# A change to a kernel

A Trainium2 kernel in raw Bass. Each change is traced through the code before it is run; then its result is given, and at the end why.

## The inputs

From the reference program:

~~~python
D_MODEL = 1024
BATCH = 1
SEQ = 512
DEPTH = 2
CHUNK = 64
Q_BLOCK = 128
N_A_LAYERS = DEPTH // 2
N_B_LAYERS = DEPTH - N_A_LAYERS
RWKV_HEAD = 64
RWKV_HEADS = D_MODEL // RWKV_HEAD
DECAY_LORA = 64
ICLR_LORA = 64
GATE_LORA = 160
LNX_EPS = 64e-5
MLA_HEADS = 16
QK_NOPE = 64
QK_ROPE = 32
V_HEAD = 64
Q_LORA = 384
KV_LORA = 256
ROPE_THETA = 10000.0
NEG_INF = -1e30
D_FF = 2816
CONV_W = 3
NORM_EPS = 1e-6
DEPTH_2 = 1
POOL_WIDTH = 512
POOL_WINDOWS = (2, 4, 8, 16)
N_POOL_GROUPS = len(POOL_WINDOWS)
POOL_GROUP = POOL_WIDTH // N_POOL_GROUPS
N_Q_HEADS = 8
N_KV_HEADS = 2
HEAD_DIM = 64
Q_GROUP = N_Q_HEADS // N_KV_HEADS
Q_WIDTH = N_Q_HEADS * HEAD_DIM
KV_WIDTH = N_KV_HEADS * HEAD_DIM
WINDOW = 128
BLOCK = 128
N_BRANCHES = 2
IN_WIDTH = POOL_WIDTH + Q_WIDTH + 2 * KV_WIDTH + N_BRANCHES * D_MODEL
D_FF_2 = ((8 * D_MODEL + 3 * 256 - 1) // (3 * 256)) * 256
EPS = 1e-6
_drawn_inputs = setup_inputs
def setup_inputs(seed=0):
    out = dict(first_inputs(seed))
    for name, value in second_inputs(seed + 1).items():
        if name != "x":
            out[name + "_2"] = value
    return out
def setup_inputs(seed=0):
    import zlib
    import numpy as np
    out = dict(_drawn_inputs(seed))
    spreads = {}
    factors = {'ffn_conv_b': 6.281,
     'a_w1': 8.0,
     'a_w2': 8.0,
     'norm_mix_2': 4.552,
     'pool_scale_2': 5.578,
     'sink_2': 64.0,
     'norm_ffn_2': 2.993}
    for name, (base, spread) in spreads.items():
        noise = np.random.default_rng([zlib.crc32(name.encode()), seed]).standard_normal(out[name].shape)
        drawn = base * np.exp(spread * noise) if base else spread * noise
        out[name] = __import__('jax').numpy.asarray(drawn.astype(out[name].dtype))
    for name, factor in factors.items():
        out[name] = (out[name] * factor).astype(out[name].dtype)
    return out
~~~

## The kernel

This version passes the check below. Parts that the changes do not touch are left out, as marked.

~~~python
from contextlib import ExitStack
import numpy as np
import concourse.bass as bass
from concourse import mybir
F32 = mybir.dt.float32
F32R = mybir.dt.float32r
ALU = mybir.AluOpType
ACT = mybir.ActivationFunctionType
AX = mybir.AxisListType
P = 128
T = 512
D = 1024
DT = D // P
TT = T // P
HEAD = 64
# ... lines 16 to 20 left out
SLOTS = 4
# ... lines 22 to 32 left out
PAD = 8
# ... lines 34 to 49 left out
TILE_VECS = ("w0", "a0", "k_k", "k_a", "r_k")
Y_BANKS = (3, 2)
V_BANK = 5
# ... lines 53 to 59 stand in the diff
def step(j, name, steps=PREP_STEPS):
    return j * len(steps) + (steps.index(name) + 1)
HEAD_TILES = (2, 3, 3)
HEAD_STEPS = [(u, k) for u in range(3 * PAIRS) for k in range(HEAD_TILES[u % 3])]
FILL_FIRST = 13
FILL_BLOCKS = {1: 3, 3: 2, 5: 3}
KL = ("k", "k", "k", "w1", "k", "k", "k", "a1", "k", "k", "g1", "g1")
KL_MIXES = {-1: ("w1", 0, 3), 0: ("w1", 3, 6), 1: ("w1", 6, 8), 3: ("a1", 0, 3), 4: ("a1", 3, 6), 5: ("a1", 6, 8),
# ... lines 68 to 83 left out
ORDER = [p[0] for p in PHASES]
UNITS = {p[0]: p[1] for p in PHASES}
# ... lines 86 to 89 left out
FLAT = [(name, u) for name in ORDER for u in range(UNITS[name])]
# ... lines 91 to 98 left out
START = starts()
FOLLOWS = dict(zip(ORDER, ORDER[1:] + ["end"]))
NORM_AT = {}
# ... lines 102 to 105 left out
    NORM_AT[_name] = (_i, _first, _n)
    _first += _n
SUMMED = ("n_wo", "n_f0out", "n_ow", "n_f1out", "n_f2", "n_final")
ON_POOL = 6
SQ_USED_AT, _first = {}, 0
for _name, (_, _, _n) in NORM_AT.items():
    SQ_USED_AT[_name] = _first
    _first += 0 if _name in SUMMED else _n - 1
NORMED_AT, _first = {}, 0
for _name, _n in (("f0", 8), ("kv", 8), ("q", 8), ("ckv", 2), ("cq", 3), ("f1", 8), ("in", 8), ("f2", 8)):
    NORMED_AT[_name] = (_first, _n)
# ... lines 117 to 124 left out
MIXES = {"r": (0, 0, "b"), "k": (1, 1, "a"), "w1": (2, 3, "b"), "a1": (3, 4, "b"), "g1": (4, 5, "b")}
# ... lines 126 to 137 left out
    return next(g for g in range(STEPS2) if fill2_before(g + 1) > at)
# ... lines 139 to 143 left out
HALF = T // 2
PART = (slice(0, HALF), slice(HALF, T))
GUESTS = 3
SPLIT_FROM = 4
BOUNDS = [("f0dn2", "n_f0out", "kvd", "n_mla", "kv", "f0", ("norm_g", 24)),
          ("o_w", "n_ow", "f1gu0", "n_f1", "f1", "o_w", ("norm_g", 40)),
          ("f1dn2", "n_f1out", "in", "n_in", "in", "f1", ("norm_g", 56)),
          ("f2dn2", "n_final", None, None, None, None, None)]
BOUND_AT = {row[0]: b for b, row in enumerate(BOUNDS)}
GUEST_UNITS = {(row[2], u): u for row in BOUNDS if row[2] for u in range(GUESTS)}
AFTER_GUEST = {("qd", u) for u in range(GUESTS)} | {(name, SLOTS + u) for name in ("f1gu0", "in") for u in range(GUESTS)}
def part_bank(u, h):
# ... lines 156 to 161 stand in the diff
FIRST_AHEAD = ((), (4,), (), (5,))
def over_units(eng, name, body, ahead=None, peel=0, wide=False):
    n, first = UNITS[name], START[name]
    def one(i, r):
        if ahead is not None and wide and isinstance(i, int) and i == 0:
# ... lines 167 to 192 left out
def ahead_of(ahead, g):
    name, u = FLAT[g]
    ahead(name, u // SLOTS, u % SLOTS, START[name][u % SLOTS] + u // SLOTS)
# ... lines 196 to 198 left out
def build(nc, dram, out_d):
    with ExitStack() as ctx:
# ... lines 201 to 207 left out
        ROW = T * 4
# ... lines 209 to 211 left out
        opnd = {n: (at(f"{n}_hi", [P, DT, T], o, F32R), at(f"{n}_lo", [P, DT, T], o + 8 * ROW, F32R))
                for n, o in (("a", A0), ("b", B0), ("c", R0))}
        raw = [at(f"w_raw{s}", [P, 8, P], W0 + 4096 * s) for s in range(SLOTS)]
        w_hi = [at(f"w_hi{s}", [P, 8, P], W0 + 16384 + 4096 * s, F32R) for s in range(SLOTS)]
        w_lo = [at(f"w_lo{s}", [P, 8, P], W0 + 32768 + 4096 * s, F32R) for s in range(SLOTS)]
# ... lines 217 to 225 left out
        sq = [at(f"sq{i}", [P, T], SQ0 + ROW * i) for i in range(2)]
# ... lines 227 to 229 left out
        rstd = at("rstd", [P, T], RSTD0)
# ... lines 231 to 234 left out
        sq_sum = gconv
        def const(name, rows=slice(0, P), lo=0, hi=None):
            a, n = CONST[name] if name in CONST else LATE[name]
            return (consts if name in CONST else late)[rows, a + lo:a + (n if hi is None else hi)]
# ... lines 239 to 252 left out
        def scratch(rows, name, shape=(P, T)):
            half = int(np.prod(shape[1:])) * 4 <= ROW // 2
# ... lines 255 to 283 left out
        down_kv, down_q = at("down_kv", [P, 2, T], M0), at("down_q", [P, 3, T], A0)
# ... lines 285 to 310 left out
        bank = [ctx.enter_context(nc.psum_tensor(f"bank{b}", [P, T], F32)) for b in range(8)]
        def signals(text):
            return [ctx.enter_context(nc.semaphore(n)) for n in text.split()]
        w_loaded, w_high, w_split, unit_done, bank_free = (
            [ctx.enter_context(nc.semaphore(f"{n}{s}")) for s in range(SLOTS)]
            for n in ("w_loaded", "w_high", "w_split", "unit_done", "bank_free"))
        (const_loaded, x_loaded, x_back, sq_ready, sq_used, sum_ready, std_ready, rstd_ready, omu_ready) = signals(
            "const_loaded x_loaded x_back sq_ready sq_used sum_ready std_ready rstd_ready omu_ready")
        pool_summed, tables_loaded = signals("pool_summed tables_loaded")
        (resid_tmp, x_ready, normed_tmp, normed_high, normed_low, h_ready, out_ready, out_stored) = signals(
            "resid_tmp x_ready normed_tmp normed_high normed_low h_ready out_ready out_stored")
# ... lines 322 to 350 left out
        half_done, half_out, half_sq, half_summed, half_sum = scored, h_ready, mix_high, rdec_ready, z_done
        half_std, half_rstd, half_tmp, half_x, half_high, half_low = v_based, v_mixed, mix_tmp, kdec_ready, mix_base, mix_low
        counted = {half_done: 8 * DT, half_out: DT + 1, half_sq: 5 * DT, half_summed: DT, half_sum: 2 * LEVELS * DT,
                   half_std: DT, half_rstd: DT, half_tmp: 5 * DT, half_x: DT, half_high: 5 * DT, half_low: 5 * DT}
        def half(signal, n):
            return signal, counted[signal] + n
# ... lines 357 to 462 left out
        def _(pool):
# ... lines 464 to 481 left out
            split = {row[1]: b for b, row in enumerate(BOUNDS)}
            def add_square(n, name, j, h=None):
                first = NORM_AT[name][1]
                if h == 0:
                    b = split[name]
                    pool.wait_ge(*half(half_sq, sq_count(b, j)))
# ... lines 488 to 504 stand in the diff
                        add_square(n, name, j)
                    continue
                for j in range(1, SPLIT_FROM):
                    add_square(n, name, j)
# ... lines 509 to 514 stand in the diff
                n = tiles_of(name, i, r)
                act.wait_ge(w_loaded[r], (c + 1) * 16)
                u = SLOTS * i + r
                guest = isinstance(i, int) and (name, u) in GUEST_UNITS
                if not guest:
                    act.wait_ge(unit_done[r], c - int(isinstance(i, int) and (name, u) in AFTER_GUEST))
                dst = g_hi[u] if guest else w_hi[r]
                act.activation(dst[:, 0:n, :], raw[r][:, 0:n, :], ACT.Copy).then_inc(w_high[r], 1)
            def square(name, source, j):
                i, first, n = NORM_AT[name]
                if j >= 2 and name in SUMMED:
                    act.wait_ge(pool_summed, SUMMED.index(name) * (ON_POOL - 1) + max(j - 2, 1))
# ... lines 527 to 536 left out
            def norm(name, source, ready):
                for j in range(NORM_AT[name][2]):
                    ready(j)
                    square(name, source, j)
                root_mean(name)
            def root_table():
                act.activation(table_of[:, :], const("eps"), ACT.Sqrt)
            def gained(name, j):
                vecs_at, first = LATE_NORM[name]
                act.activation(opnd["b" if name == "q" else "a"][0][:, j, :], x[:, j, :], ACT.Copy,
                               scale=vec(vecs_at, first + j))\
                    .then_inc(normed_high, 1)
            def late_norm(name, tag, ready):
                for j in range(DT):
                    ready(j)
                    gained(tag, j)
                    square(name, lambda j: x[:, j, :], j)
                root_mean(name)
            def square_part(b, name, source, j, h):
# ... lines 556 to 562 stand in the diff
                    act.wait_ge(pool_summed, SUMMED.index(name) * (ON_POOL - 1) + j - 2)
                act.activation(sq[(first + j) % 2][:, PART[h]], source(j)[:, PART[h]], ACT.Square)\
                    .then_inc(sq_ready if h else half_sq, 1)
# ... lines 566 to 572 stand in the diff
                    act.wait_ge(rstd_ready, i)
                act.activation(std[:, PART[h]], bank[6 - h if before else 7][:, PART[h]], ACT.Sqrt, scale=1.0 / (n * P),
                               bias=const("eps")).then_inc(std_ready if h else half_std, 1)
            def gained_part(b, tag, j, h):
                vecs_at, first = LATE_NORM[tag]
                act.wait_ge(*((x_ready, RESID_AT[BOUNDS[b][5]] + j + 1) if h else half(half_x, DT * b + j + 1)))
                act.activation(opnd["a"][0][:, j, PART[h]], x[:, j, PART[h]], ACT.Copy, scale=vec(vecs_at, first + j))\
                    .then_inc(normed_high if h else half_high, 1)
# ... lines 581 to 590 stand in the diff
                    r, c = u % SLOTS, START[phase][u % SLOTS] + u // SLOTS
                    if read is not None:
                        act.wait_ge(*((unit_done[r], c + 1) if h else half(half_done, half_count(b, u))))
                        read(u, PART[h], part_bank(u, h)).then_inc(bank_free[r] if h else half_out, 1)
                    act.wait_ge(*((bank_free[r], c + 1) if h else half(half_out, half_count(b, u))))
                    square_part(b, post, source, u, h)
                for u in range(SPLIT_FROM):
                    r, c = u % SLOTS, START[phase][u % SLOTS] + u // SLOTS
                    ahead_of(high, FLAT.index((phase, u + LEAD)))
                    if read is not None:
                        act.wait_ge(unit_done[r], c + 1)
# ... lines 602 to 618 left out
                for j in range(DT):
# ... lines 620 to 625 left out
                    elif j == 5:
                        ahead_of(high, FLAT.index((then, 0)) + 3)
                for j in range(DT):
                    gained_part(b, tag, j, 1)
# ... lines 630 to 635 stand in the diff
                    if read is not None:
                        act.wait_ge(unit_done[r], c + 1)
                        read(i, r).then_inc(bank_free[r], 1)
                    act.wait_ge(bank_free[r], c + 1)
                    square(name, source, SLOTS * i + r)
# ... lines 641 to 648 left out
            def normed(name, dst):
                first, n = NORMED_AT[name]
                for j in range(n):
                    act.wait_ge(normed_tmp, SCALED_AT[name] + j + 1)
                    act.activation(dst[0][:, j, :], tmp[j % 2][:, :], ACT.Copy).then_inc(normed_high, 1)
# ... lines 654 to 658 left out
            def mix_high_of(phase, j, par):
                q, _, dst = MIXES[phase]
# ... lines 661 to 694 left out
            def mix_group(at_unit):
                if at_unit not in KL_MIXES:
                    return
                phase, lo, hi = KL_MIXES[at_unit]
# ... lines 699 to 703 left out
            def read_kl(i, r, c):
# ... lines 705 to 709 left out
                else:
                    rows, dst, kind = {3: (slice(0, 64), lora_wa, ACT.Tanh), 7: (slice(64, P), lora_wa, ACT.Copy),
# ... lines 712 to 748 left out
            def natural_copy(q, n):
                b, dst = ((0, a_nat), (1, b_nat), (2, k_nat), (3, v_nat))[n]
# ... lines 751 to 848 left out
            def ffn(tag):
                for p, kt in enumerate(PARTS):
                    hidden = HIDDEN_AT[tag] + sum(PARTS[:p])
                    def gate_up(i, r, c):
# ... lines 853 to 865 left out
                        else:
# ... lines 867 to 871 left out
                            act.activation(tile(opnd["b"][0], 2 * i + r // 2), tmp[(r // 2) % 2][:, :], ACT.Copy)\
                                .then_inc(hid_high, 1)
                    wide = tag != "f2" and p == 0
                    over_units(act, f"{tag}gu{p}", gate_up, high, peel=int(wide), wide=wide)
                    if p < len(PARTS) - 1:
# ... lines 877 to 889 stand in the diff
            normed("ckv", ckv)
            norm("n_cq", lambda j: down_q[:, j, :], lambda j: act.wait_ge(bank_free[j], START["qd"][j] + 1))
            def read_v(n):
                for e, c in enumerate(V_ORDER):
                    act.wait_ge(*((vt_done, n * (TT - 1) + e + 1) if e < TT - 1 else (unit_done[n], START["vt"][n] + 1)))
# ... lines 895 to 1030 left out
        def _(dve):
            def low(name, i, r, c):
# ... lines 1033 to 1041 left out
            def root(name, dst=rstd):
                i = NORM_AT[name][0]
                dve.wait_ge(std_ready, i + 1)
                dve.reciprocal(dst[:, :], std[:, :]).then_inc(rstd_ready, 1)
                dve.wait_ge(rstd_ready, i + 1)
            def gained_low(name, j):
                vecs_at, first = LATE_NORM[name]
                dve.wait_ge(normed_high, NORMED_AT[name][0] + j + 1)
                hi, lo = opnd["b" if name == "q" else "a"]
                dve.scalar_tensor_tensor(lo[:, j, :], x[:, j, :], vec(vecs_at, first + j),
                                         hi[:, j, :].bitcast(F32), ALU.mult, ALU.subtract)\
                    .then_inc(normed_low, 1)
            def reciprocal_part(b, name, h, before=False):
                i = NORM_AT[name][0]
# ... lines 1056 to 1062 stand in the diff
                def out_part(u, h):
                    r, c = u % SLOTS, START[phase][u % SLOTS] + u // SLOTS
                    if add:
                        dve.wait_ge(*((unit_done[r], c + 1) if h else half(half_done, half_count(b, u))))
                        dve.tensor_tensor(dst[:, u, PART[h]], dst[:, u, PART[h]], bank[part_bank(u, h)][:, PART[h]], ALU.add)\
                            .then_inc(bank_free[r] if h else half_out, 1)
                def scaled(j, h):
                    at_h = PART[h]
                    if j >= 2:
                        dve.wait_ge(*((x_ready, RESID_AT[resid] + j - 1) if h else half(half_x, DT * b + j - 1)))
                    dve.scalar_tensor_tensor(tmp[j % 2][:, at_h], m[:, j, at_h], vec(gain[0], gain[1] + j), rstd[:, at_h],
                                             ALU.mult, ALU.mult).then_inc(resid_tmp if h else half_tmp, 1)
                def added(j, h):
                    at_h = PART[h]
# ... lines 1077 to 1079 left out
                def low_part(j, h):
                    at_h = PART[h]
# ... lines 1082 to 1139 left out
                for j in range(DT):
                    if j + 2 < DT:
                        scaled(j + 2, 1)
                    low_part(j, 1)
                    if j + 2 < DT:
# ... lines 1145 to 1150 stand in the diff
                    k = RESID_AT[name] + j
                    dve.scalar_tensor_tensor(tmp[j % 2][:, :], m[:, j, :], vec(gain[0], gain[1] + j), rstd[:, :],
                                             ALU.mult, ALU.mult).then_inc(resid_tmp, 1)
                    dve.wait_ge(resid_tmp, k + 1)
                    dve.tensor_tensor(x[:, j, :], x[:, j, :], tmp[j % 2][:, :], ALU.add).then_inc(x_ready, 1)
# ... lines 1156 to 1159 left out
            def normed(name, src, gain, dst, factor=rstd):
                first, n = NORMED_AT[name]
                def scale(j):
                    dve.scalar_tensor_tensor(tmp[j % 2][:, :], src(j), vec(gain[0], gain[1] + j), factor[:, :],
                                             ALU.mult, ALU.mult).then_inc(normed_tmp, 1)
                if first:
                    dve.wait_ge(normed_low, first)
                scale(0)
                for j in range(n):
                    if j + 1 < n:
                        if j >= 1:
                            dve.wait_ge(normed_low, first + j)
                        scale(j + 1)
                    dve.wait_ge(normed_high, first + j + 1)
                    dve.tensor_tensor(dst[1][:, j, :], tmp[j % 2][:, :], dst[0][:, j, :].bitcast(F32),
                                      ALU.subtract).then_inc(normed_low, 1)
# ... lines 1176 to 1180 left out
            def mix_low_of(phase, j, par):
                q, _, dst = MIXES[phase]
# ... lines 1183 to 1225 left out
            def mix_group(at_unit):
                if at_unit not in KL_MIXES:
                    return
                phase, lo, hi = KL_MIXES[at_unit]
# ... lines 1230 to 1348 left out
            def core(j, ahead=True):
# ... lines 1350 to 1402 left out
                half = const("ident_half").unsqueeze(1).broadcast_to([P, TT, HEAD])
# ... lines 1404 to 1457 left out
            for u in range(SLOTS, UNITS["w_o"] + LEAD + 1):
                ahead_of(low, WO + u)
            root("n_wo")
            dve.wait_ge(x_back, 16 * (DT // 2 + 1))
# ... lines 1462 to 1467 stand in the diff
                    def gate_up(i, r, c):
                        h = 2 * i + (hidden + r // 2)
                        if r % 2 == 0:
                            dve.wait_ge(unit_done[r], c + 1)
# ... lines 1472 to 1500 left out
                    def read_down_proj(i, r, c):
                        t = SLOTS * i + r
                        dst = tile(x if tag == "f2" else m, t)
                        dve.wait_ge(unit_done[r], c + 1)
                        if p == 0 and tag != "f2":
                            dve.tensor_copy(dst, bank[r][:, :]).then_inc(bank_free[r], 1)
# ... lines 1507 to 1509 left out
                    wide = tag != "f2" and p == 0
                    over_units(dve, f"{tag}gu{p}", gate_up, low, peel=int(wide), wide=wide)
                    if p:
                        wait_evacuated(dve, f"{tag}dn{p - 1}")
# ... lines 1514 to 1539 stand in the diff
                dve.tensor_tensor(rope_a[BOTTOM, :], b[TOP, :], const("cossin", TOP), ALU.mult).then_inc(rope_term, 1)
                return dve.tensor_tensor(rope_b[BOTTOM, 0:T], b[BOTTOM, :], const("cossin", BOTTOM), ALU.mult)
            def shared_keys():
                dve.wait_ge(bank_free[2], START["kvd"][2] + 1)
# ... lines 1544 to 1546 left out
                for e in range(2):
                    for p in range(2):
                        dve.tensor_tensor(kf[e][p][NOPE:QK, :], rope_a[NOPE:QK, :], rope_b[NOPE:QK, 0:T], ALU.add)\
                            .then_inc(shared_rows, 1)
            root("n_ckv", rstd_kv)
            normed("ckv", lambda j: down_kv[:, j, :], ("kv_a_norm", 0), ckv, rstd_kv)
# ... lines 1553 to 1559 stand in the diff
                    ahead_of(low, FLAT.index(("heads", 0)) + u)
            root("n_cq")
            for p in range(2):
# ... lines 1563 to 1637 left out
            def pool_deviation(g):
# ... lines 1639 to 1642 left out
                while k < w:
                    dst = win[pool_steps[0] % 2]
# ... lines 1645 to 1658 left out
            def pooling(i, r, c):
                u = SLOTS * i + r
                dve.wait_ge(unit_done[r], c + 1)
                if u < 6:
                    dst = z2[:, u, PAD:PAD + T] if u < 4 else (k2, v2)[u - 4][:, :]
# ... lines 1664 to 1761 left out
        def _(pe):
            def dense(name, operand, ready=None, then=None, norm_of=None, wide=None, inside=None, count=WIDE):
                def body(i, r, c):
                    hi, lo = operand(r)
                    kt = KS[name][r]
                    if wide is not None and isinstance(i, int) and SLOTS * i + r < count:
                        if r == 0 and (name, 0) in GUEST_UNITS:
                            wide_halves(name, (hi, lo))
                        elif r == 0:
                            wide_start(name, (hi, lo), ready, wide or None, count)
                        return
                    pe.wait_ge(w_split[r], c + 1)
                    pe.wait_ge(bank_free[r], c)
                    for k in range(kt):
                        if inside is not None and isinstance(i, int) and i == 0:
                            inside(r, k)
                        if ready is not None and r == 0:
                            ready(r, k)
                        for n, (w, a) in enumerate(((w_hi, hi), (w_lo, hi), (w_hi, lo))):
                            mm = pe.matmul(bank[r][:, :], w[r][:, k, :], a[:, k, :],
                                           start=(k == 0 and n == 0), stop=(k == kt - 1 and n == 2))
                    mm.then_inc(unit_done[r], 1)
                    if then is not None:
                        then(i, r)
                    if norm_of is not None and SLOTS * i + r:
                        sum_squares(norm_of, SLOTS * i + r - 1)
                if name in BOUND_AT:
                    dense_halves(name, operand(0), ready, body)
                elif norm_of is None:
                    over_units(pe, name, body, peel=int(UNITS[name] > SLOTS and name not in STRAIGHT and (wide is not None or inside is not None)))
                else:
                    for u in range(UNITS[name]):
                        body(u // SLOTS, u % SLOTS, START[name][u % SLOTS] + u // SLOTS)
                    sum_squares(norm_of, UNITS[name] - 1)
            def dense_halves(name, operand, ready, body):
# ... lines 1797 to 1801 left out
                for h in range(2):
                    for u in range(SPLIT_FROM, DT):
# ... lines 1804 to 1809 left out
                        elif u == DT - 1:
                            pe.wait_ge(*half(half_out, half_count(b, u)))
# ... lines 1812 to 1815 left out
                        mm.then_inc(unit_done[r] if h else half_done, 1)
                if BOUNDS[b][2] is None:
                    sum_part(b, post, 1)
            def sum_part(b, name, h):
# ... lines 1820 to 1826 stand in the diff
                for j in range(ON_POOL - 1, n):
                    if j >= ON_POOL:
                        pe.wait_ge(*((sq_ready, first + j + 1) if h else half(half_sq, sq_count(b, j))))
                    source = sq_sum if j < ON_POOL else sq[(first + j) % 2]
# ... lines 1831 to 1845 stand in the diff
                hi, lo = operand
                for u in range(GUESTS):
                    pe.wait_ge(w_split[u], START[name][u] + 1)
                    pe.wait_ge(bank_free[u], START[name][u])
                for h in range(2):
# ... lines 1851 to 1857 stand in the diff
                                mm = pe.matmul(bank[u][:, PART[h]], w[u][:, k, :], a[:, k, PART[h]],
                                               start=(k == 0 and n == 0), stop=(k == DT - 1 and n == 2))
                            if h and k == DT - 1:
                                mm.then_inc(unit_done[u], 1)
            def wide_start(name, operand, ready, norm, count):
                hi, lo = operand
                for u in range(count):
                    pe.wait_ge(w_split[u], START[name][u] + 1)
                    pe.wait_ge(bank_free[u], START[name][u])
# ... lines 1867 to 1876 left out
            def sum_squares(name, j):
# ... lines 1878 to 1887 left out
                source = sq_sum if name in SUMMED and j == j0 else sq[(first + j) % 2]
# ... lines 1889 to 1893 left out
            def norm(name):
                for j in range(NORM_AT[name][2]):
                    sum_squares(name, j)
            def normed(name):
                return lambda r, k: pe.wait_ge(normed_low, NORMED_AT[name][0] + k + 1)
# ... lines 1899 to 1921 left out
            HP = [slice(0, HEAD), slice(HEAD, P)]
# ... lines 1923 to 2015 left out
            def core(j, ahead=True):
# ... lines 2017 to 2076 left out
                for c in range(TT):
                    for h in range(2):
                        for p in range(2):
                            dst = bank[1 - h][HP[p], :].rearrange("p (two c n) -> p two c n", two=2, c=TT)
# ... lines 2081 to 2108 left out
                for ch in range(1, NCH):
                    if ch > 1:
                        pe.wait_ge(state_ready, j * (NCH - 2) + (ch - 1))
                    before = gain if ch == 1 else states
                    at_ch = 0 if ch == 1 else ch
                    if ch < NCH - 1:
# ... lines 2115 to 2120 left out
                        if j + 2 < DT:
                            half = (ch - 1) % 2 * (T // 2)
# ... lines 2123 to 2163 left out
            sum_squares("n_wo", 7)
            def ffn(tag):
                for p, kt in enumerate(PARTS):
# ... lines 2167 to 2173 stand in the diff
                    dense(f"{tag}dn{p}", lambda r: opnd["b"], hidden_low,
# ... lines 2175 to 2181 stand in the diff
                pe.wait_ge(normed_low, NORMED_AT["ckv"][0] + 2)
                for e, tok in enumerate(V_ORDER):
# ... lines 2184 to 2191 stand in the diff
                                           w[r][:, TT * k:TT * (k + 1), :].rearrange("p g n -> p (g n)"),
                                           start=(k == 0 and first == 0), stop=(k == 1 and first == 2))
                    mm.then_inc(vt_done if e < TT - 1 else unit_done[r], 1)
# ... lines 2195 to 2198 left out
            def fill(step):
# ... lines 2200 to 2206 left out
                if k == 0:
                    pe.wait_ge(w_split[r], c + 1)
                    if u >= 2:
                        before, n = head_unit(u - 2)
# ... lines 2211 to 2265 left out
            for g in range(8 * PAIRS):
# ... lines 2267 to 2270 left out
                before = FILL_FIRST + 8 * i + sum(n for at_t, n in FILL_BLOCKS.items() if at_t < t)
# ... lines 2272 to 2281 left out
            def beside_in(i, r):
                u = SLOTS * i + r
                if u == 7:
                    pe.wait_ge(bank_free[1], START["in"][1] + 2)
# ... lines 2286 to 2288 left out
                if 5 <= u < 9:
                    g = u - 5
                    if g == 0:
                        pe.wait_ge(pool_loaded, 16)
                    pe.wait_ge(pool_dev, g + 1)
                    if g >= 2:
# ... lines 2295 to 2301 stand in the diff
                    r, c = unit2(v)
                    hi, lo = opnd["a"] if v < 8 else yp
                    if k == 0:
                        if v == 8:
                            pe.wait_ge(pool_low, 4)
                        pe.wait_ge(w_split[r], c + 1)
                        if v >= 2:
                            before, n = unit2(v - 2)
                            pe.wait_ge(bank_free[before], n + 1)
# ... lines 2311 to 2373 left out
def constants():
# ... lines 2375 to 2403 left out
    count = []
# ... lines 2405 to 2447 left out
        first = 0
# ... lines 2449 to 2494 left out
~~~

## The check

Each version is built for the chip and then run in the instruction-level simulator with its race detector on. The run must end, and the outputs must be finite and agree with the reference within bounds. A version can fail by a data race, a semaphore race, a deadlock, NaN or inf, wrong values, a read of memory that it has not written, or a refusal by the build. The simulator fills memory that was never written with NaN and refuses most reads of bytes that still belong to an earlier tile.

## Change 1, to the kernel above

~~~diff
--- before.py
+++ after.py
@@ -53,7 +53,8 @@
 LOADS = 9
 WO_BANK = (5, 6, 0, 1, 2, 3, 4, 5)
 V_EARLY = 3
-V_ORDER = (3, 0, 1, 2)
+QD_BANK = (3, 4, 0)
+V_ORDER = (2, 1, 3, 0)
 FIRST_V = ((1, 0), (1, 2), (0, 2))
 SCORES = ((0, 0), (0, 1), (1, 0), (1, 1), (1, 2), (0, 2), (1, 3), (0, 3))
 SCORE_PAIRS = (((0, 0),), ((0, 1),), ((1, 0),), ((1, 1),), ((1, 2), (0, 2)), ((1, 3), (0, 3)))
@@ -156,6 +157,7 @@
     return (4, 5, 6, 3)[u - SPLIT_FROM] if h else u % SLOTS
 def half_count(b, u):
     return SPLIT_FROM * b + u - SPLIT_FROM + 1
+SUMS = ON_POOL - SPLIT_FROM + DT - 1
 def sq_count(b, n):
     return (DT + SPLIT_FROM) * b + n - SPLIT_FROM + 1
 WIDE = 2
@@ -488,17 +490,28 @@
                     if j == SPLIT_FROM:
                         pool.wait_ge(pool_summed, n * (ON_POOL - 1) + j - 1)
                     else:
-                        pool.wait_ge(*half(half_summed, 2 * b + j - SPLIT_FROM))
+                        pool.wait_ge(*half(half_summed, SUMS * b + j - SPLIT_FROM))
                 else:
                     pool.wait_ge(sq_ready, first + j + 1)
                     if j > 1:
                         pool.wait_ge(pool_summed, n * (ON_POOL - 1) + j - 1)
-                    elif n:
-                        pool.wait_ge(sum_ready, NORM_AT[SUMMED[n - 1]][0] + 1)
+                    else:
+                        pool.wait_ge(sum_ready, NORM_AT[name][0])
                 at_h = slice(0, T) if h is None else PART[h]
                 before = sq[first % 2] if j == 1 else sq_sum
                 pool.tensor_tensor(sq_sum[:, at_h], before[:, at_h], sq[(first + j) % 2][:, at_h], ALU.add)\
                     .then_inc(pool_summed if h != 0 else half_summed, 1)
+            def add_x_square(b, name, j, h):
+                first = NORM_AT[name][1]
+                at_h = PART[h]
+                pool.wait_ge(*((sq_ready, first + j + 1) if h else half(half_sq, sq_count(b, DT + j))))
+                if j == 1:
+                    pool.wait_ge(*((std_ready, NORM_AT[name][0]) if h else half(half_std, 2 * b + 1)))
+                else:
+                    pool.wait_ge(*((sq_used, SQ_USED_AT[name] + j - 1) if h else half(half_summed, SUMS * b + 1 + j)))
+                before = sq[first % 2] if j == 1 else sq_sum
+                pool.tensor_tensor(sq_sum[:, at_h], before[:, at_h], sq[(first + j) % 2][:, at_h], ALU.add)\
+                    .then_inc(sq_used if h else half_summed, 1)
             for n, name in enumerate(SUMMED):
                 if name not in split:
                     for j in range(1, ON_POOL):
@@ -509,6 +522,11 @@
                 for h in range(2):
                     for j in range(SPLIT_FROM, ON_POOL):
                         add_square(n, name, j, h)
+                b = split[name]
+                if BOUNDS[b][2]:
+                    for h in range(2):
+                        for j in range(1, DT):
+                            add_x_square(b, BOUNDS[b][3], j, h)
         @block.scalar
         def _(act):
             def high(name, i, r, c):
@@ -556,7 +574,7 @@
                 _, first, _ = NORM_AT[name]
                 if j >= ON_POOL:
                     if h == 0:
-                        act.wait_ge(*half(half_summed, 2 * b + j - ON_POOL + 1))
+                        act.wait_ge(*half(half_summed, SUMS * b + j - ON_POOL + 1))
                     else:
                         act.wait_ge(pool_summed, SUMMED.index(name) * (ON_POOL - 1) + j - 2)
                 else:
@@ -566,7 +584,7 @@
             def root_part(b, name, h, before=False):
                 i, first, n = NORM_AT[name]
                 if h == 0:
-                    act.wait_ge(*half(half_sum, (DT + 1) * b + (DT + 1 if before else 1)))
+                    act.wait_ge(*half(half_sum, 2 * b + 1 + int(before)))
                     act.wait_ge(*(half(half_rstd, 2 * b + 1) if before else (rstd_ready, i)))
                 else:
                     act.wait_ge(sum_ready, i + 1)
@@ -581,10 +599,11 @@
             def square_x(b, name, j, h):
                 _, first, _ = NORM_AT[name]
                 if j >= 2:
-                    act.wait_ge(*((sq_used, SQ_USED_AT[name] + j - 1) if h else half(half_sum, (DT + 1) * b + 1 + j - 1)))
+                    used = max(j - 2, 1)
+                    act.wait_ge(*((sq_used, SQ_USED_AT[name] + used) if h else half(half_summed, SUMS * b + 2 + used)))
                 act.activation(sq[(first + j) % 2][:, PART[h]], x[:, j, PART[h]], ACT.Square)\
                     .then_inc(sq_ready if h else half_sq, 1)
-            def token_halves(phase, source, read=None):
+            def token_halves(phase, source, read=None, aside=None):
                 b = BOUND_AT[phase]
                 _, post, then, pre, tag, _, _ = BOUNDS[b]
                 def out_part(u, h):
@@ -630,6 +649,8 @@
                     square_x(b, pre, j, 1)
                     if j == 1:
                         root_part(b, pre, 0, True)
+                if aside is not None:
+                    aside()
                 root_part(b, pre, 1, True)
             def square_units(phase, name, source, read=None, tag=None, then=None):
                 def body(i, r, c):
@@ -877,13 +898,15 @@
                         over_units(act, f"{tag}dn{p}", lambda i, r, c: None, high)
             ffn("f0")
             root_table()
-            token_halves("f0dn2", lambda j: m[:, j, :])
-            for j in range(DT):
-                if j == 6:
-                    act.wait_ge(unit_done[2], START["kvd"][2] + 1)
-                gained("q", j)
-            for u in (1, 2):
-                ahead_of(high, FLAT.index(("qd", 0)) + u)
+            def first_queries():
+                for j in range(DT):
+                    if j == 3:
+                        ahead_of(high, FLAT.index(("qd", 1)))
+                    elif j == 6:
+                        act.wait_ge(unit_done[2], START["kvd"][2] + 1)
+                    gained("q", j)
+            token_halves("f0dn2", lambda j: m[:, j, :], aside=first_queries)
+            ahead_of(high, FLAT.index(("qd", 2)))
             norm("n_ckv", lambda j: down_kv[:, j, :], lambda j: act.wait_ge(bank_free[j], START["kvd"][j] + 1))
             for u in (3, 4):
                 ahead_of(high, FLAT.index(("qd", 0)) + u)
@@ -1056,7 +1079,7 @@
                 dve.wait_ge(*((std_ready, i + 1) if h else half(half_std, 2 * b + 1 + int(before))))
                 dve.reciprocal(rstd[:, PART[h]], std[:, PART[h]]).then_inc(rstd_ready if h else half_rstd, 1)
                 dve.wait_ge(*((rstd_ready, i + 1) if h else half(half_rstd, 2 * b + 1 + int(before))))
-            def token_halves(phase, add=True):
+            def token_halves(phase, add=True, aside=None):
                 b = BOUND_AT[phase]
                 _, post, then, pre, tag, resid, gain = BOUNDS[b]
                 dst = m if tag else x
@@ -1145,6 +1168,8 @@
                         added(j + 2, 1)
                     if j == 3:
                         reciprocal_part(b, pre, 0, True)
+                if aside is not None:
+                    aside()
                 reciprocal_part(b, pre, 1, True)
             def residual(name, gain, tag=None):
                 for j in range(DT):
@@ -1462,6 +1487,11 @@
             residual("w_o", ("norm_g", 8), "f0")
             ahead_of(low, FLAT.index(("f0gu0", 0)) + 3)
             root("n_f0")
+            def first_queries():
+                for j in range(DT):
+                    if j == 3:
+                        ahead_of(low, FLAT.index(("qd", 1)))
+                    gained_low("q", j)
             def ffn(tag):
                 for p, kt in enumerate(PARTS):
                     hidden = HIDDEN_AT[tag] + sum(PARTS[:p])
@@ -1514,26 +1544,21 @@
                     if p < len(PARTS) - 1:
                         over_units(dve, f"{tag}dn{p}", read_down_proj, low)
                     else:
-                        token_halves(f"{tag}dn{p}")
+                        token_halves(f"{tag}dn{p}", aside=first_queries if tag == "f0" else None)
             def x_tile(j):
                 return x[:, j, :]
             dve.memset(gpad[:, 0:2], 0.0).then_inc(zeroed, 1)
             dve.wait_ge(zeroed, 2)
             ffn("f0")
-            for j in range(2):
-                gained_low("q", j)
             dve.wait_ge(const_loaded, 16 * LOADS)
-            def read_down(name, dst, r):
+            def read_down(name, dst, r, b):
                 dve.wait_ge(unit_done[r], START[name][r] + 1)
-                dve.tensor_tensor(dst[:, r, :], bank[r][:, :], rstd[:, :], ALU.mult).then_inc(bank_free[r], 1)
+                dve.tensor_tensor(dst[:, r, :], bank[b][:, :], rstd[:, :], ALU.mult).then_inc(bank_free[r], 1)
             for r in range(2):
-                read_down("kvd", down_kv, r)
-            for j in range(2, DT):
-                gained_low("q", j)
+                read_down("kvd", down_kv, r, r)
             dve.wait_ge(unit_done[2], START["kvd"][2] + 1)
             dve.tensor_tensor(k_rope[:, :], bank[2][:, :], rstd[:, :], ALU.mult).then_inc(bank_free[2], 1)
-            for u in (1, 2):
-                ahead_of(low, FLAT.index(("qd", 0)) + u)
+            ahead_of(low, FLAT.index(("qd", 2)))
             rope_a, rope_b = gconv, gpad
             TOP, BOTTOM = slice(0, HEAD), slice(HEAD, P)
             def rotate(b):
@@ -1553,7 +1578,7 @@
             for u in (3, 4):
                 ahead_of(low, FLAT.index(("qd", 0)) + u)
             for r in range(3):
-                read_down("qd", down_q, r)
+                read_down("qd", down_q, r, QD_BANK[r])
             shared_keys()
             def head_low(u):
                 if u < 3 * PAIRS + LEAD:
@@ -1820,7 +1845,7 @@
                 i, first, n = NORM_AT[name]
                 if h == 0:
                     pe.wait_ge(std_ready, i)
-                    pe.wait_ge(*half(half_summed, 2 * b + 2))
+                    pe.wait_ge(*half(half_summed, SUMS * b + 2))
                 else:
                     pe.wait_ge(*half(half_std, 2 * b + 1))
                     pe.wait_ge(pool_summed, (SUMMED.index(name) + 1) * (ON_POOL - 1))
@@ -1831,15 +1856,17 @@
                     mm = pe.matmul(bank[7][:, PART[h]], const("ones"), source[:, PART[h]], start=(j == ON_POOL - 1),
                                    stop=(j == n - 1))
                 mm.then_inc(sum_ready if h else half_sum, 1)
-            def sum_x(b, name, k, h):
-                i, first, n = NORM_AT[name]
-                pe.wait_ge(*((sq_ready, first + k + 1) if h else half(half_sq, sq_count(b, DT + k))))
-                mm = pe.matmul(bank[6 - h][:, PART[h]], const("ones"), sq[(first + k) % 2][:, PART[h]], start=(k == 0),
-                               stop=(k == n - 1))
-                if k < n - 1:
-                    mm.then_inc(sq_used if h else half_sum, 1)
-                else:
-                    mm.then_inc(sum_ready if h else half_sum, 1)
+            def sum_x(b, name, h):
+                n = NORM_AT[name][2]
+                pe.wait_ge(*((sq_used, SQ_USED_AT[name] + n - 1) if h else half(half_summed, SUMS * (b + 1))))
+                pe.matmul(bank[6 - h][:, PART[h]], const("ones"), sq_sum[:, PART[h]], start=True, stop=True)\
+                    .then_inc(sum_ready if h else half_sum, 1)
+            def sum_inside(name, unit):
+                b = next(n for n, row in enumerate(BOUNDS) if row[2] == name)
+                def inside(r, k):
+                    if (r, k) == (unit, 2):
+                        sum_x(b, BOUNDS[b][3], 1)
+                return inside
             def wide_halves(name, operand):
                 b = next(n for n, row in enumerate(BOUNDS) if row[2] == name)
                 _, post, _, pre, tag, _, _ = BOUNDS[b]
@@ -1851,7 +1878,8 @@
                     for k in range(DT):
                         if (h, k) == (0, 2):
                             sum_part(b, post, 1)
-                        sum_x(b, pre, k, h)
+                        elif (h, k) == (1, 2):
+                            sum_x(b, pre, 0)
                         pe.wait_ge(*((normed_low, NORMED_AT[tag][0] + k + 1) if h else half(half_low, DT * b + k + 1)))
                         for u in range(GUESTS):
                             for n, (w, a) in enumerate(((g_hi, hi), (g_lo, hi), (g_hi, lo))):
@@ -2167,7 +2195,8 @@
                     hidden = HIDDEN_AT[tag] + sum(PARTS[:p])
                     dense(f"{tag}gu{p}", lambda r: opnd["a"], normed(tag),
                           wide={"f0": "n_f0", "f1": "n_f1"}.get(tag) if p == 0 else None,
-                          count=GUESTS if tag == "f1" else WIDE)
+                          count=GUESTS if tag == "f1" else WIDE,
+                          inside=sum_inside("f1gu0", 3) if (tag, p) == ("f1", 0) else None)
                     def hidden_low(r, k):
                         s = 1 + 2 * (k % 2)
                         pe.wait_ge(bank_free[s], START[f"{tag}gu{p}"][s] + k // 2 + 1)
@@ -2175,7 +2204,20 @@
                           norm_of={"f0": "n_f0out", "f1": "n_f1out", "f2": "n_final"}[tag] if p == len(PARTS) - 1 else None)
             ffn("f0")
             dense("kvd", lambda r: opnd["a"], normed("kv"), wide="n_mla", count=GUESTS)
-            dense("qd", lambda r: opnd["b"], normed("q"), lambda i, r: norm("n_ckv") if r == 0 else None)
+            for u in range(3):
+                c = START["qd"][u]
+                pe.wait_ge(w_split[u], c + 1)
+                pe.wait_ge(*((bank_free[0], c) if u == 2 else (bank_free[3 - 2 * u], START["qd"][3 - 2 * u])))
+                for k in range(DT):
+                    if (u, k) == (0, 3):
+                        sum_x(0, "n_mla", 1)
+                    elif (u, k) == (1, 6):
+                        norm("n_ckv")
+                    pe.wait_ge(normed_low, NORMED_AT["q"][0] + k + 1)
+                    for n, (w, a) in enumerate(((w_hi, opnd["b"][0]), (w_lo, opnd["b"][0]), (w_hi, opnd["b"][1]))):
+                        mm = pe.matmul(bank[QD_BANK[u]][:, :], w[u][:, k, :], a[:, k, :], start=(k == 0 and n == 0),
+                                       stop=(k == DT - 1 and n == 2))
+                mm.then_inc(unit_done[u], 1)
             def values(n):
                 r, c = n, START["vt"][n]
                 pe.wait_ge(w_split[r], c + 1)
@@ -2184,8 +2226,9 @@
                     if n:
                         pe.wait_ge(vt_free if e < TT - 1 else bank_free[0],
                                    e + 1 if e < TT - 1 else START["vt"][0] + 1)
-                    elif tok < 3:
-                        pe.wait_ge(bank_free[tok], START["vt"][tok])
+                    else:
+                        pe.wait_ge(*((bank_free[tok], START["qd"][tok]) if tok in (1, 2) else
+                                     (bank_free[QD_BANK.index(tok)], START["vt"][QD_BANK.index(tok)])))
                     for k in range(2):
                         for first, (w, a) in enumerate(((w_hi, ckv[0]), (w_lo, ckv[0]), (w_hi, ckv[1]))):
                             mm = pe.matmul(bank[tok][:, :], a[:, k, cols(tok)],
@@ -2295,7 +2338,7 @@
                         pe.wait_ge(pool_tmp, g - 1)
                     pe.matmul(bank[4 + 2 * (g % 2)][:, :], pool_w[:, g, :], dev2[:, :], start=True, stop=True)\
                         .then_inc(pool_done, 1)
-            dense("in", lambda r: opnd["a"], normed("in"), beside_in, wide="n_in", count=GUESTS)
+            dense("in", lambda r: opnd["a"], normed("in"), beside_in, wide="n_in", count=GUESTS, inside=sum_inside("in", 3))
             def fill2(g):
                 for v, k in FILL2[fill2_before(g):fill2_before(g + 1)]:
                     name, u = UNITS2[v]
~~~

### Trace

1. Hunks in order.
- Constants: `QD_BANK = (3, 4, 0)`, `V_ORDER = (2, 1, 3, 0)`, `SUMS = 6-4+8-1 = 9`.
- Pool: `add_square` rebased from 2b to 9b, and its j = 1 wait becomes `sum_ready >= NORM_AT[name][0]`. New `add_x_square` (`sq`, `sq_sum`, `half_summed`, `sq_used`) runs for boundaries 0 to 2.
- ScalarE: `square_part`, `root_part` and `square_x` waits rebased; `aside` inserted before the last `root_part`; q operand work moved into it.
- VectorE: the same `aside`; `read_down` takes a bank.
- TensorE: `sum_x` becomes one matmul on `sq_sum`, at (1,2) of `wide_halves` for half 0, and inside qd unit 0, f1gu0 unit 3 or in unit 3 for half 1. The qd loop is written out; first-pass V waits change.

2. Count on `half_summed`. Per boundary, Pool increments for half 0 at j=4,5 and then at j=1..7, which makes 9. The last boundary has `None` and adds 2. At b=1: first x add gives 12, and `add_x_square` j=2 waits 9+1+2=12; j=7 waits 17 and makes 18; `sum_x` waits `SUMS * (b + 1)` = 18. `sum_part` waits 11, the count after the post adds. All agree.

3. Is `sq` overwritten too early? `square_x` j=2 overwrites square 0, and j=3 overwrites square 1; both are read by add 1. `used = max(j - 2, 1)` gives 1 and 1, so the wait is 9b+3. j=7 gives used=5: square 5 was read by add 5. The last two squares are covered by `sum_x` waiting on add 7, whose result `root_part` awaits before a later norm can write `sq`.

4. Does `sq_used` mix two incrementing engines? Pool adds 7, equal to `_n - 1` in `SQ_USED_AT`. Its first increment follows `std_ready >= i`, which follows earlier TensorE sums. TensorE increments for n_ckv come after `sum_x(0, "n_mla", 1)` at (0,3), which waits for all seven; n_ckv stands at (1,6). The two runs of increments are ordered.

5. Is `sq_sum` overwritten while the post sum reads it? Half 0 x add 1 waits `half_std` 2b+1 and half 1 waits `std_ready` i, each produced by a root that follows the corresponding `sum_part`. For the next post norm, `sum_ready >= NORM_AT[name][0]` demands every earlier norm, n_mla/n_f1/n_in among them. The former wait on the previous summed norm is included.

6. `sq_sum = gconv`, and `rope_a` is gconv too; FFN gating presumably uses it as well. For f1gu0 the reading matmul now comes at unit 3, after units 0 to 2 have finished. Can VectorE gate unit 0 into gconv first? VectorE is still in `token_halves`, whose last line `reciprocal_part(b, pre, 1, True)` waits `std_ready`, which needs that matmul. For rope, `shared_keys` follows `read_down("qd", ...)`, which waits qd unit 0, issued around `sum_x`. No overwrite.

7. `half_sum` now gets 2 per boundary: `sum_part` and `sum_x`. `root_part` waits 2b+1 and 2b+2. Consistent, including b=3 at 7.

8. Does the moved half 0 sum deadlock? ScalarE waits for it after j=1 of half 1. TensorE reaches (1,2) after `normed_low` for k=0,1, supplied by `low_part(0,1)` and `low_part(1,1)` from gains ScalarE has already issued. `sum_x` precedes the k=2 wait. The Pool adds it needs use half 0 squares, already issued, and post half 1 sums, done at (0,2). The chain closes without a loop.

9. Half 1 in f1gu0 and in: unit 3 waits `w_split[3]` and `bank_free[3]`. The ScalarE split is `ahead_of(high, FLAT.index((then, 0)) + 3)` inside `token_halves`. VectorE's counterpart is in left-out lines; `FIRST_AHEAD` begins at units 4 and 5, so unit 3 is to be split earlier there too. `inside` fires because `i` is an integer there; in f1gu0 that is because the first trip is peeled.

10. Half 1 in qd. Unit 0 needs qd 0's weights, which are kvd index+3, and q tiles 0 to 2. At k=3 the sum comes before the wait for q tile 3. VectorE at j=3 waits for ScalarE's `high` of qd 1, free by `AFTER_GUEST`. ScalarE at j=6 waits for kvd unit 2, finished before qd. Then `root_part` gets its sum. No cycle.

11. Removed separation: `gained_low` j>=2 formerly followed `read_down` of kvd units 0 and 1. Could `opnd["b"]` low tiles still hold guest weights? Guest addresses are left out. ScalarE writes high tiles 0 to 5 without a kvd wait and waits only at j=6. Low tiles 6 and 7 follow `normed_high` of those tiles, hence that wait. D_FF has 22 tiles, so a last part of 6 would leave just tiles 6 and 7 free for a guest during f0dn2; tiles 0 to 5 then hold hidden data already consumed. The printed lines show no conflict.

12. qd banks. Unit 0 in bank 3 waits `bank_free[3]`, covering f0dn2 unit 7, the last user. Unit 1 in bank 4: that held half 1 of unit 4, evacuated before its square was summed. Unit 2 in bank 0 waits with slot 2's number, `START["qd"][2]`, on slot 0. Were the two starts unequal, is bank 0 still read? The n_ckv sum at (1,6) uses squares that ScalarE makes after `bank_free[j], START["kvd"][j] + 1`, so bank 0 has been read out.

13. qd unit 1 needs `bank_free[1]` from kvd `read_down`, which follows VectorE's reciprocal and so `sum_x` in unit 0. Unit 2's weights are split after `k_rope`, before `root("n_ckv")`. ScalarE splits qd 2 before the n_ckv squares. These run forward.

14. V first pass: bank 2 waits kvd unit 2, bank 1 kvd unit 1, bank 3 qd unit 0 through slot 0, bank 0 qd unit 2 through slot 2. Each index matches `QD_BANK`. Readers loop over `V_ORDER`. The last bank read is now 0 in place of 2; the first heads' bank waits are left out, so that point is undecided. Bank 4 is read before n_cq, on which heads depend.

15. Sum banks: `sum_x` writes 6 and 5 as before, later than before. Bank 6 held half 1 of unit 6, already added before `sum_part` half 1 at (0,2). Bank 5 held unit 5. In `in`, banks 4 and 6 are reused only from unit 5. The PSUM collision rule of the Trainium skill, one engine at a time per bank and quadrant, is kept by these waits. Pool touches only SBUF, as that skill demands.

16. Weighing: no printed line yields a certain fault. The riskiest new access is `sq_sum` in gconv until unit 3, closed by VectorE's `reciprocal_part` wait. Residual risk lies in the unseen guest layout and in the reuse of bank 0 after V. The forecast is a pass.

Verdict before the run: it passes the check (chance of passing: 80 in 100).

### Result

The version passed the check.

## Why change 1 passed

A near version deadlocked:

~~~text
DeadlockException: Deadlock detected!
simulate(): machine quiescent with 6 timeline(s) still parked — deadlock:
  Core 0: ACT waits for PE, PE waits for ACT.
  The program has branches, so an instruction said to be still to come may never run.
  Core 0: ACT is stuck at I-3264 (EventSemaphore, just before kernel.py:591): sum_ready (Sem125) is 4 and must be >= 5. PE I-16220 (Matmult, kernel.py:1855) would add 1, but comes 7 instructions after I-16211, where PE is stuck; 8 more instructions would add to it.
[cut]
~~~

From that version to this one (the hunks that bear on the fault; 4 others are left out):

~~~diff
--- before.py
+++ after.py
@@ -54,5 +54,6 @@
 WO_BANK = (5, 6, 0, 1, 2, 3, 4, 5)
 V_EARLY = 3
-V_ORDER = (3, 0, 1, 2)
+QD_BANK = (3, 4, 0)
+V_ORDER = (2, 1, 3, 0)
 FIRST_V = ((1, 0), (1, 2), (0, 2))
 SCORES = ((0, 0), (0, 1), (1, 0), (1, 1), (1, 2), (0, 2), (1, 3), (0, 3))
@@ -649,4 +650,6 @@
                     if j == 1:
                         root_part(b, pre, 0, True)
+                if aside is not None:
+                    aside()
                 root_part(b, pre, 1, True)
             def square_units(phase, name, source, read=None, tag=None, then=None):
@@ -896,11 +899,13 @@
             ffn("f0")
             root_table()
-            token_halves("f0dn2", lambda j: m[:, j, :])
-            for j in range(DT):
-                if j == 6:
-                    act.wait_ge(unit_done[2], START["kvd"][2] + 1)
-                gained("q", j)
-            for u in (1, 2):
-                ahead_of(high, FLAT.index(("qd", 0)) + u)
+            def first_queries():
+                for j in range(DT):
+                    if j == 3:
+                        ahead_of(high, FLAT.index(("qd", 1)))
+                    elif j == 6:
+                        act.wait_ge(unit_done[2], START["kvd"][2] + 1)
+                    gained("q", j)
+            token_halves("f0dn2", lambda j: m[:, j, :], aside=first_queries)
+            ahead_of(high, FLAT.index(("qd", 2)))
             norm("n_ckv", lambda j: down_kv[:, j, :], lambda j: act.wait_ge(bank_free[j], START["kvd"][j] + 1))
             for u in (3, 4):
@@ -1164,4 +1169,6 @@
                     if j == 3:
                         reciprocal_part(b, pre, 0, True)
+                if aside is not None:
+                    aside()
                 reciprocal_part(b, pre, 1, True)
             def residual(name, gain, tag=None):
@@ -1481,4 +1488,9 @@
             ahead_of(low, FLAT.index(("f0gu0", 0)) + 3)
             root("n_f0")
+            def first_queries():
+                for j in range(DT):
+                    if j == 3:
+                        ahead_of(low, FLAT.index(("qd", 1)))
+                    gained_low("q", j)
             def ffn(tag):
                 for p, kt in enumerate(PARTS):
@@ -1533,5 +1545,5 @@
                         over_units(dve, f"{tag}dn{p}", read_down_proj, low)
                     else:
-                        token_halves(f"{tag}dn{p}")
+                        token_halves(f"{tag}dn{p}", aside=first_queries if tag == "f0" else None)
             def x_tile(j):
                 return x[:, j, :]
@@ -1539,18 +1551,13 @@
             dve.wait_ge(zeroed, 2)
             ffn("f0")
-            for j in range(2):
-                gained_low("q", j)
             dve.wait_ge(const_loaded, 16 * LOADS)
-            def read_down(name, dst, r):
+            def read_down(name, dst, r, b):
                 dve.wait_ge(unit_done[r], START[name][r] + 1)
-                dve.tensor_tensor(dst[:, r, :], bank[r][:, :], rstd[:, :], ALU.mult).then_inc(bank_free[r], 1)
+                dve.tensor_tensor(dst[:, r, :], bank[b][:, :], rstd[:, :], ALU.mult).then_inc(bank_free[r], 1)
             for r in range(2):
-                read_down("kvd", down_kv, r)
-            for j in range(2, DT):
-                gained_low("q", j)
+                read_down("kvd", down_kv, r, r)
             dve.wait_ge(unit_done[2], START["kvd"][2] + 1)
             dve.tensor_tensor(k_rope[:, :], bank[2][:, :], rstd[:, :], ALU.mult).then_inc(bank_free[2], 1)
-            for u in (1, 2):
-                ahead_of(low, FLAT.index(("qd", 0)) + u)
+            ahead_of(low, FLAT.index(("qd", 2)))
             rope_a, rope_b = gconv, gpad
             TOP, BOTTOM = slice(0, HEAD), slice(HEAD, P)
@@ -2198,6 +2205,18 @@
             ffn("f0")
             dense("kvd", lambda r: opnd["a"], normed("kv"), wide="n_mla", count=GUESTS)
-            dense("qd", lambda r: opnd["b"], normed("q"), lambda i, r: norm("n_ckv") if r == 0 else None,
-                  inside=sum_inside("kvd", 0))
+            for u in range(3):
+                c = START["qd"][u]
+                pe.wait_ge(w_split[u], c + 1)
+                pe.wait_ge(*((bank_free[0], c) if u == 2 else (bank_free[3 - 2 * u], START["qd"][3 - 2 * u])))
+                for k in range(DT):
+                    if (u, k) == (0, 3):
+                        sum_x(0, "n_mla", 1)
+                    elif (u, k) == (1, 6):
+                        norm("n_ckv")
+                    pe.wait_ge(normed_low, NORMED_AT["q"][0] + k + 1)
+                    for n, (w, a) in enumerate(((w_hi, opnd["b"][0]), (w_lo, opnd["b"][0]), (w_hi, opnd["b"][1]))):
+                        mm = pe.matmul(bank[QD_BANK[u]][:, :], w[u][:, k, :], a[:, k, :], start=(k == 0 and n == 0),
+                                       stop=(k == DT - 1 and n == 2))
+                mm.then_inc(unit_done[u], 1)
             def values(n):
                 r, c = n, START["vt"][n]
~~~

The change moves the half 1 sum of "n_mla" into qd unit 0. `root_part(b, pre, 1, True)` on ScalarE then waits for a matmul that stands behind TensorE waits, so none of those waits may depend on that root.

In the near version `inside=sum_inside("kvd", 0)` put the sum at k = 2 of qd unit 0. Ahead of it stood `pe.wait_ge(bank_free[r], c)` on slot 0, met by `read_down` of kvd, and `normed_low` for q tiles 0 and 1, which needs `gained("q", j)`. Both came after `token_halves` ended, so after the root (ScalarE) or its reciprocal (VectorE). The message shows that circle: `sum_ready` is 4, must be >= 5, and the matmul that would add 1 is behind TensorE's stuck I-16211. Which wait I-16211 is, the message does not print; likely one of these two.

The passing version cuts both edges. `aside()` stands before the last `root_part` and `reciprocal_part`, so q tiles 0 to 2 come first. Unit 0 writes bank 3 and waits `bank_free[3]`, which no kvd read must raise. The sum at (0, 3) precedes that k's `normed_low` wait. The rule, that no wait before a producer may need its consumer, comes from the code and the message.

On a chip. No chip run of this version is shown, and a pass in the simulator leaves that open.

The trace in hindsight. The forecast was right, and steps 10, 12 and 13 reached the deciding order: tiles 0 to 2, then the sum, with unit 0 in bank 3 and no kvd read awaited before unit 1. Step 12 treated bank 3 as a question of reuse and did not say that waiting on `bank_free[0]` there would close a circle. Step 16 ranked gconv as the riskiest place; the near run shows the order around `root_part` was.

Step 8 is loose in "and post half 1 sums, done at (0,2)": the first half 0 x add itself waits `half(half_std, 2 * b + 1)`, the root of the post half 0 sum; the post half 1 sum is needed through ScalarE's `root_part(b, post, 1)`, which stands ahead of half 0 squares 5 to 7.

Steps 6, 9, 11 and 14 leaned on left-out lines: FFN use of gconv, VectorE's unit 3 split, guest addresses, the heads' bank waits. The pass settles them for the simulator only.

To carry over. When a reduction's matmul is moved into a later matmul loop, list every wait ahead of it on TensorE, operand tiles and bank releases alike, and check that none is met only by work queued behind the reduction's consumer.
